# A change to a kernel

A Trainium2 kernel in Tile. Each change is traced through the code before it is run; then its result is given, and at the end why.

## The inputs

From the reference program:

~~~python
D_MODEL = 2048
BATCH = 1
SEQ = 1024
DEPTH = 1
DEC_BATCH = 1
DEC_SEQ = 512
PAST_LEN = 128
N_META = 16
MIX_WIDTH = D_MODEL
F_GROUPS = 4
F_GROUP_DIM = 128
F_WIDTH = F_GROUPS * F_GROUP_DIM
MLA_HEADS = 8
Q_LORA = 768
KV_LORA = 512
QK_NOPE = 128
QK_ROPE = 64
V_HEAD = 128
MLA_WIDTH = MLA_HEADS * V_HEAD
ROPE_THETA = 10000.0
DIFF_HEADS = 4
DIFF_QK = 64
DIFF_V = 2 * DIFF_QK
DIFF_WIDTH = DIFF_HEADS * DIFF_V
REL_BUCKETS = 32
REL_MAX_DIST = 128
Q_BLOCK = 128
NORM_EPS = 1e-6
IN_SIZES = [F_WIDTH, Q_LORA, KV_LORA, QK_ROPE,
            DIFF_HEADS * 2 * DIFF_QK, DIFF_HEADS * 2 * DIFF_QK, DIFF_WIDTH, MIX_WIDTH]
IN_WIDTH = sum(IN_SIZES)
IN_SPLITS = [int(v) for v in np.cumsum(IN_SIZES[:-1])]
kernel_name = 'hybrid_fnet_mla_diffattn_encoder'
_drawn_inputs = setup_inputs
def setup_inputs(seed: int = 0) -> dict:
    key = jax.random.key(seed)
    ks = jax.random.split(key, 20)
    nrm = jax.random.normal
    f32 = jnp.float32
    return {
        'x_prompt': nrm(ks[0], (BATCH, SEQ, D_MODEL), f32),
        'x_sample': nrm(ks[1], (DEC_BATCH, DEC_SEQ, D_MODEL), f32),
        'meta_tokens': nrm(ks[2], (N_META, D_MODEL), f32),
        'rel_bias': 0.1 * nrm(ks[3], (REL_BUCKETS, DIFF_HEADS), f32),
        'final_norm': 1.0 + 0.01 * nrm(ks[4], (D_MODEL,), f32),
        'norm_w': 1.0 + 0.01 * nrm(ks[5], (DEPTH, D_MODEL), f32),
        'w_in': nrm(ks[6], (DEPTH, D_MODEL, IN_WIDTH), f32) * D_MODEL ** -0.5,
        'w_fmix': nrm(ks[7], (DEPTH, F_GROUPS, F_GROUP_DIM, F_GROUP_DIM), f32) * F_GROUP_DIM ** -0.5,
        'q_norm': 1.0 + 0.01 * nrm(ks[8], (DEPTH, Q_LORA), f32),
        'w_uq': nrm(ks[9], (DEPTH, Q_LORA, MLA_HEADS * (QK_NOPE + QK_ROPE)), f32) * Q_LORA ** -0.5,
        'kv_norm': 1.0 + 0.01 * nrm(ks[10], (DEPTH, KV_LORA), f32),
        'w_ukv': nrm(ks[11], (DEPTH, KV_LORA, MLA_HEADS * (QK_NOPE + V_HEAD)), f32) * KV_LORA ** -0.5,
        'lam_q1': 0.1 * nrm(ks[12], (DEPTH, DIFF_QK), f32),
        'lam_k1': 0.1 * nrm(ks[13], (DEPTH, DIFF_QK), f32),
        'lam_q2': 0.1 * nrm(ks[14], (DEPTH, DIFF_QK), f32),
        'lam_k2': 0.1 * nrm(ks[15], (DEPTH, DIFF_QK), f32),
        'diff_norm': 1.0 + 0.01 * nrm(ks[16], (DEPTH, DIFF_V), f32),
        'w_o': nrm(ks[17], (DEPTH, MIX_WIDTH, D_MODEL), f32) * MIX_WIDTH ** -0.5,
    }
def setup_inputs(seed=0):
    import zlib
    import numpy as np
    out = dict(_drawn_inputs(seed))
    spreads = {}
    factors = {'rel_bias': 12.562,
     'final_norm': 187.014,
     'norm_w': 8.0,
     'q_norm': 28.314,
     'kv_norm': 30.299,
     'lam_q1': 3.529,
     'lam_q2': 200.0,
     'diff_norm': 200.0}
    for name, (base, spread) in spreads.items():
        noise = np.random.default_rng([zlib.crc32(name.encode()), seed]).standard_normal(out[name].shape)
        drawn = base * np.exp(spread * noise) if base else spread * noise
        out[name] = __import__('jax').numpy.asarray(drawn.astype(out[name].dtype))
    for name, factor in factors.items():
        out[name] = (out[name] * factor).astype(out[name].dtype)
    return out
~~~

## The kernel

This version passes the check below. Parts that the changes do not touch are left out, as marked.

~~~python
import math
from contextlib import ExitStack
import numpy as np
import concourse.bass as bass
from concourse import mybir
from concourse.masks import make_identity
F32 = mybir.dt.float32
F32R = mybir.dt.float32r
AF = mybir.ActivationFunctionType
ALU = mybir.AluOpType
AX = mybir.AxisListType
PSUM = bass.MemoryType.PSUM
DRAM = bass.MemoryType.DRAM
P = 128
D = 2048
NM = 16
KD = D // P
MLA_H = 8
DIFF_H = 4
MLA_SCALE = 1.0 / math.sqrt(192.0)
LAM_INIT = 0.2
NDELTA = 2064
DELTA0 = -1039
KINDS = [("cq", 6, False), ("ckv", 4, True), ("kr", 1, True), ("uf", 4, True),
# ... lines 25 to 30 left out
NBLK = _n
class Group:
    def __init__(self, i, s, nq, meta, chunk, nchunk, sc, fr, fch, fw, early, pebufs, btbufs):
        self.early = early
        self.pebufs, self.btbufs = pebufs, btbufs
# ... lines 36 to 41 left out
        self.fr, self.fch, self.fw = fr, fch, fw
        self.half = s // 2
G1 = Group(0, 1040, 1024, True, 126, 8, [(0, 0, 346), (512, 346, 346), (1024, 692, 348)], 105, 5, 260, 2, 5, 1)
G2 = Group(1, 528, 512, False, 124, 4, [(0, 0, 264), (512, 264, 264)], 89, 3, 264, 1, 5, 2)
class K:
    def __init__(self, tc, ins, outs):
        self.tc = tc
        self.nc = tc.nc
        self.ins = ins
        self.outs = outs
        self.scr = [{}, {}]
        self.uid = 0
# ... lines 54 to 56 left out
    def t(self, pool, shape, tag, dt=F32, bufs=None):
        kw = {} if bufs is None else {"bufs": bufs}
        return pool.tile(shape, dt, tag=tag, name=self.nm(tag), **kw)
    def split(self, hi, lo, src, scale=None):
        nc = self.nc
        if scale is None:
            nc.scalar.copy(hi, src)
            nc.vector.tensor_tensor(lo, src, hi.bitcast(F32), ALU.subtract)
        else:
            nc.scalar.activation(hi, src, AF.Copy, scale=scale)
            nc.vector.scalar_tensor_tensor(lo, src, scale, hi.bitcast(F32), ALU.mult, ALU.subtract)
    def rms_cols(self, sp, pp, acc, n, denom, eps):
        nc = self.nc
        ch = 104 if n == 1040 else 128
        m = n // ch
        ps = self.t(pp, [P, 512], "T")
        for c in range(m):
            nc.tensor.matmul(ps[0:ch, c:c + 1], acc[:, c * ch:(c + 1) * ch], self.ones, start=True, stop=True)
        v = self.t(sp, [P, 16], "rc", bufs=4)
        nc.vector.tensor_scalar(v[0:ch, 0:m], ps[0:ch, 0:m], 1.0 / denom, eps, ALU.mult, ALU.add)
        r = self.t(sp, [P, 16], "rc", bufs=4)
        nc.gpsimd.tensor_tensor(r[0:ch, 0:m], v[0:ch, 0:m], self.mhalf[0:ch, 0:m], ALU.pow)
        return r, ch, m
    def rms_rows(self, pp, cols, rb):
        nc = self.nc
        r, ch, m = cols
        for c0 in range(0, m, 4):
            k = min(4, m - c0)
            pb = self.t(pp, [P, 512], "T")
            for c in range(k):
                nc.tensor.transpose(pb[:, c * ch:(c + 1) * ch],
                                    r[0:ch, c0 + c:c0 + c + 1].broadcast_to([ch, P]), self.ident[0:ch, 0:ch])
            nc.scalar.copy(rb[:, c0 * ch:(c0 + k) * ch], pb[:, 0:k * ch])
# ... lines 90 to 111 left out
        ls = self.t(cp, [P, 2], "ls")
# ... lines 113 to 119 left out
    def scratch(self, dp):
        for g in (G1, G2):
# ... lines 122 to 132 left out
            for b in range(16):
                s["y", b] = self.t(dp, [P, g.nq], f"y{b}_{g.i}")
        self.bvec = self.t(dp, [DIFF_H, NDELTA], "bvec")
    def w_order(self):
        out = []
        def block(name, b, step, nk):
            return [(self.ins[name][b], k0, step) for k0 in range(0, nk, step)]
        for g in (G1, G2):
            ups = [p for b in range(12) for p in block("wuq", b, 3, 6)] + [p for b in range(16) for p in block("wukv", b, 4, 4)]
            first = [block("win", b, 4, KD) for b in range(g.early)]
            ins = [p for ps in zip(*first) for p in ps]
            ins += [p for b in range(g.early, NBLK) for p in block("win", b, 4, KD)]
            out += ins + ups
        for _ in range(3):
            out += [p for b in range(16) for p in block("wo", b, 4, KD)]
        return out
    def next_w(self):
        nc = self.nc
        while len(self.w_ready) < 3 and self.w_next < len(self.w_list):
            src, k0, n = self.w_list[self.w_next]
            self.w_next += 1
            wr = self.t(self.wp, [P, 4, P], "wr")
            wh = self.t(self.wp, [P, 4, P], "wh", F32R)
            wl = self.t(self.wp, [P, 4, P], "wl", F32R)
            nc.sync.dma_start(wr[:, 0:n, :], src[:, k0:k0 + n, :])
            self.split(wh[:, 0:n, :], wl[:, 0:n, :], wr[:, 0:n, :])
            self.w_ready.append((wh, wl, k0, n))
        return self.w_ready.pop(0)
    def piece(self, w, accs, xh, xl, off, nk):
        wh, wl, k0, n = w
        for kk in range(n):
            k = k0 + kk
            for ip, (ww, x) in enumerate(((wh, xh), (wh, xl), (wl, xh))):
                for ps, c, m in accs:
                    self.nc.tensor.matmul(ps, ww[:, kk, :], x[k][:, off + c:off + c + m],
                                          start=(k == 0 and ip == 0), stop=(k == nk - 1 and ip == 2))
            yield 3 * sum(m for _, _, m in accs) / 2400.0
    def accs(self, pp, n):
        cuts = [(0, 348), (348, 346), (694, 346)] if n == 1040 else [(c, 512) for c in range(0, n, 512)]
        return [(self.t(pp, [P, 512], "A")[:, 0:m], c, m) for c, m in cuts]
    def project(self, accs, xh, xl, off, nk, step):
        for _ in range(0, nk, step):
            yield from self.piece(self.next_w(), accs, xh, xl, off, nk)
    def evac(self, dst, lst, rb, off):
        nc = self.nc
        for ps, c, n in lst:
            nc.vector.tensor_tensor(dst[:, c:c + n], ps, rb[:, off + c:off + c + n], ALU.mult)
    def inproj_load(self, g, xp, sp, pp):
        nc = self.nc
        n = 1040 if g.meta else 512
        t0 = 0 if g.meta else 1040
        xh, xl = [None] * KD, [None] * KD
        for k in reversed(range(KD)):
            xh[k] = self.t(xp, [P, n], f"xh{k}", F32R, 1)
            xl[k] = self.t(xp, [P, n], f"xl{k}", F32R, 1)
        acc = self.t(sp, [P, n], "ssq", bufs=1)
        rb = self.t(sp, [P, n], "rb", bufs=1)
        firsts = [self.accs(pp, g.nq) for _ in range(g.early)]
        def load(k):
            xr = self.t(sp, [P, n], "stage")
            nc.sync.dma_start(xr, self.ins["xt"][k * P:(k + 1) * P, t0:t0 + n])
            self.split(xh[k], xl[k], xr, self.g_in[:, k:k + 1])
            if k == 0:
                nc.scalar.activation(acc, xr, AF.Square)
            else:
                sq = self.t(sp, [P, n], "tmp")
                nc.scalar.activation(sq, xr, AF.Square)
                (nc.vector if k % 2 else nc.gpsimd).tensor_tensor(acc, acc, sq, ALU.add)
        def run():
            for k0 in range(0, KD, 4):
                ws = []
                for k in range(k0, k0 + 4):
                    load(k)
                if g.meta:
                    ws = [self.next_w() for _ in range(g.early)]
                    its = [self.piece(w, f, xh, xl, NM, KD) for w, f in zip(ws, firsts)]
                    for costs in zip(*its):
                        yield sum(costs)
                else:
                    yield from self.piece(self.next_w(), firsts[0], xh, xl, 0, KD)
        return (xh, xl, rb, firsts, acc), run()
    def inproj(self, g, loaded, sp, pp, hook=None):
# ... lines 215 to 217 left out
        xh, xl, rb, firsts, acc = loaded
        later = []
        blocks = [(name, b, cnt, m) for name, cnt, m in KINDS for b in range(cnt)]
        waiting = [(blk, f) for blk, f in zip(blocks, firsts)]
        sacc = None
        def finish(blk, lst):
# ... lines 224 to 229 left out
            if name in ("cq", "ckv"):
# ... lines 231 to 238 left out
                if b == cnt - 1:
# ... lines 240 to 242 left out
                    def rows():
                        r2 = self.t(sp, [P, n], "rb2", bufs=1)
                        self.rms_rows(pp, cols[0], r2)
                        s["r", name] = self.t(self.dp, [P, nn], f"r{name}_{g.i}")
                        nc.sync.dma_start(s["r", name], r2[:, 0:nn])
                    later.append((3, rows))
            elif name == "gate":
                th = self.t(sp, [P, n], "tmp")
                nc.scalar.activation(th[:, 0:nn], st[:, 0:nn], AF.Tanh, scale=0.5)
                nc.vector.scalar_tensor_tensor(th[:, 0:nn], th[:, 0:nn], 1.0, st[:, 0:nn], ALU.add, ALU.mult)
                nc.sync.dma_start(s[name, b], th[:, 0:nn])
            elif name == "kr":
                rt = self.rope_tab(sp, nn, 0 if g.meta else NM)
                ro = self.rope(sp, st, nn, n, rt)
                nc.sync.dma_start(s[name, b], ro[:, 0:nn])
            else:
                nc.sync.dma_start(s[name, b], st[:, 0:nn])
        cols0 = self.rms_cols(sp, pp, acc, n, float(D), 1e-6)
        ready = False
        for blk in blocks[len(firsts):]:
            name, b, cnt, m = blk
            if name == "uf" and b == 0 and hook:
                later.append((1, hook))
            lst = self.accs(pp, n if m else g.nq)
            first = True
            for c in self.project(lst, xh, xl, NM if (g.meta and not m) else 0, KD, 4):
                yield c
                if not ready and not first:
                    self.rms_rows(pp, cols0, rb)
                    for w in waiting:
                        finish(*w)
                    ready = True
                first = False
            finish(blk, lst)
            for i, (d, f) in enumerate(later):
                if d == 1:
                    f()
            later = [(d - 1, f) for d, f in later if d > 1]
        while later:
            for d, f in later:
                if d == 1:
                    f()
            later = [(d - 1, f) for d, f in later if d > 1]
    def rope_tab(self, sp, n, pos0):
        tabs = []
        for j in range(2):
            tb = self.t(sp, [P, n], f"rope{j}", bufs=1)
            self.nc.sync.dma_start(tb, self.ins["rope"][:, j, pos0:pos0 + n])
            tabs.append(tb)
        return tabs
    def rope(self, sp, a, nn, n, tabs):
        nc = self.nc
        sw = self.t(sp, [P, n], "tmp")
        for i, j in enumerate((32, 0, 96, 64)):
            nc.scalar.copy(sw[32 * i:32 * i + 32, 0:nn], a[j:j + 32, 0:nn])
        nc.vector.tensor_tensor(sw[:, 0:nn], sw[:, 0:nn], tabs[1], ALU.mult)
        ro = self.t(sp, [P, n], "tmp")
        nc.vector.tensor_tensor(ro[:, 0:nn], a[:, 0:nn], tabs[0], ALU.mult)
        nc.vector.tensor_tensor(ro[:, 0:nn], ro[:, 0:nn], sw[:, 0:nn], ALU.add)
        return ro
    def upproj_load(self, g, name, xp, sp):
        nc = self.nc
        isq = name == "cq"
        kk, nn, gam = (6, g.nq, self.g_q) if isq else (4, 1040 if g.meta else 512, self.g_kv)
        hs, ls = [], []
        for k in range(kk):
            raw = self.t(sp, [P, nn], "stage")
            nc.sync.dma_start(raw, self.scr[g.i][name, k])
            hi = self.t(xp, [P, nn], f"uh{name}{k}", F32R, 1)
            lo = self.t(xp, [P, nn], f"ul{name}{k}", F32R, 1)
            self.split(hi, lo, raw, gam[:, k:k + 1])
            hs.append(hi)
            ls.append(lo)
        return hs, ls
    def upproj(self, g, name, loaded, sp, pp):
        nc = self.nc
        s = self.scr[g.i]
        isq = name == "cq"
        kk, nn = (6, g.nq) if isq else (4, 1040 if g.meta else 512)
        hs, ls = loaded
        rb = self.t(sp, [P, nn], "rb", bufs=1)
        nc.sync.dma_start(rb, s["r", name])
        if isq:
            tabs = self.rope_tab(sp, nn, NM)
        for b in range(12 if isq else 16):
            ws = [self.next_w() for _ in range(2 if isq else 1)]
            st = self.t(sp, [P, nn], "stage")
            for c, m in ([(0, 348), (348, 346), (694, 346)] if nn == 1040 else [(c, 512) for c in range(0, nn, 512)]):
                acc = [(self.t(pp, [P, 512], "A")[:, 0:m], c, m)]
                for w in ws:
                    yield from self.piece(w, acc, hs, ls, 0, kk)
                self.evac(st, acc, rb, 0)
            if not isq:
                nc.sync.dma_start(s["vm" if b % 2 else "kn", b // 2], st)
            elif b < 8:
                nc.sync.dma_start(s["qn", b], st)
            else:
                nc.sync.dma_start(s["qr", b - 8], self.rope(sp, st, nn, nn, tabs))
    def load_keys(self, dst, g, name, b, rows=None):
        nc = self.nc
        parts = [(0, 0, 0, 1040)] if g.meta else [(0, 0, 0, 16), (1, 16, 0, 512)]
# ... lines 344 to 350 left out
    def fourier(self, g, sp, pp, gap):
# ... lines 352 to 354 left out
        S = g.s
        R = g.fr * g.fch
# ... lines 357 to 359 left out
        cs = self.t(sp, [P, 2, P], "cs", bufs=1)
        nc.sync.dma_start(cs, self.ins["dft"])
        loads = []
        def load(gi):
            u = self.t(sp, [P, S], "fu")
            self.load_keys(u, g, "uf", gi)
            wm = self.t(sp, [P, P], "fw")
            nc.sync.dma_start(wm, self.ins["wfmix"][gi])
            gt = self.t(sp, [P, g.nq], "fg")
            nc.sync.dma_start(gt, s["gate", gi])
            loads.append((u, wm, gt))
        load(0)
        for j in range(2):
            tb = self.t(sp, [g.fr, g.fch, 2, h], f"ft{j}", F32R, 1)
            nc.gpsimd.dma_start(tb, ft[j])
            tabs.append(tb)
        yield gap
        def prep(gi):
            u, wm, gt = loads[gi]
            ab_ps = self.t(pp, [P, 512], "T")
            for j in range(2):
                nc.tensor.matmul(ab_ps[:, j * P:(j + 1) * P], cs[:, j, :], wm, start=True, stop=True)
            ab = self.t(sp, [P, 2, P], "fab")
            nc.scalar.activation(ab, ab_ps[:, 0:256].rearrange("p (a b) -> p a b", a=2), AF.Copy, scale=norm)
# ... lines 384 to 397 left out
            for j in range(2):
                zh = self.t(sp, [g.fr, g.fch, P], f"fzh{j}", F32R)
                zl = self.t(sp, [g.fr, g.fch, P], f"fzl{j}", F32R)
                for c0 in range(0, g.fch, 4):
                    k = min(4, g.fch - c0)
                    ps = self.t(pp, [P, 512], "T")
                    for c in range(k):
                        nc.tensor.matmul(ps[0:g.fr, c * P:(c + 1) * P], xs[j][:, (c0 + c) * g.fr:(c0 + c + 1) * g.fr],
                                         ab[:, j, :], start=True, stop=True)
                    self.split(zh[:, c0:c0 + k, :], zl[:, c0:c0 + k, :],
                               ps[0:g.fr, 0:k * P].rearrange("p (a b) -> p a b", a=k))
                    yield gap / 2
                zs.append((zh, zl))
            return zs, gt
        def post(gi, zs, gt):
            ys = [self.t(sp, [P, h], f"fy{j}", bufs=1) for j in range(2)]
            for q in range(0, h, g.fw):
                yp = self.t(pp, [P, 1536], "S")
                for j, (zh, zl) in enumerate(zs):
                    o = yp[:, 512 * j:512 * j + g.fw]
                    for c in range(g.fch):
                        for ip, (z, hl) in enumerate(((zh, 0), (zh, 1), (zl, 0))):
                            nc.tensor.matmul(o, z[:, c, :], tabs[j][:, c, hl, q:q + g.fw],
                                             start=(c == 0 and ip == 0), stop=(c == g.fch - 1 and ip == 2))
                    nc.scalar.copy(ys[j][:, q:q + g.fw], o)
                yield gap
            yt = self.t(sp, [P, g.nq], "fyt", bufs=1)
            n1 = h - NM + 1
            nc.vector.tensor_tensor(yt[:, 0:n1], ys[0][:, NM - 1:h], ys[1][:, NM - 1:h], ALU.subtract)
            nc.vector.tensor_tensor(yt[:, g.nq - 1:n1 - 1:-1], ys[0][:, 0:h - 1], ys[1][:, 0:h - 1], ALU.add)
            nc.vector.tensor_tensor(yt, yt, gt, ALU.mult)
            nc.sync.dma_start(s["y", gi], yt)
        cur = yield from prep(0)
        for gi in range(4):
            if gi < 3:
                load(gi + 1)
                nxt = yield from prep(gi + 1)
            yield from post(gi, *cur)
            cur = nxt
    def values(self, g, ap, pp, raw, gap):
        nc = self.nc
        v96 = self.t(ap, [P, 3, 32], "v96", bufs=1)
        nc.vector.tensor_copy(v96, raw[:, 0:32].unsqueeze(1).broadcast_to([P, 3, 32]))
        vh = self.t(ap, [g.kc, g.nkc, P], "vh", F32R)
        vl = self.t(ap, [g.kc, g.nkc, P], "vl", F32R)
        vt = self.t(ap, [96, P], "vt", F32R)
        for c0 in range(0, g.nkc, 4):
            ps = self.t(pp, [P, 4, P], "T")
            for c in range(4):
                a = 32 + (c0 + c) * g.kc
                nc.tensor.transpose(ps[0:g.kc, c, :], raw[:, a:a + g.kc], self.ident)
            self.split(vh[:, c0:c0 + 4, :], vl[:, c0:c0 + 4, :], ps[0:g.kc])
            yield gap
        ps = self.t(pp, [P, 4, P], "T")
        nc.tensor.transpose(ps[0:96, 0, :], v96.rearrange("p a b -> p (a b)"), self.ident)
        nc.scalar.copy(vt, ps[0:96, 0, :])
        nc.vector.tensor_tensor(vt[32:64], ps[32:64, 0, :], vt[32:64].bitcast(F32), ALU.subtract)
        yield gap
        return vh, vl, vt
# ... lines 457 to 467 left out
    def mla_ops(self, g, ap, pp):
        nc = self.nc
        s = self.scr[g.i]
        S = g.s
        st0 = {}
        def init():
            raw = self.t(ap, [P, S], "raw")
            self.load_keys(raw, g, "kr", 0)
            kr = self.t(ap, [P, S], "kr", F32R, 1)
            nc.scalar.copy(kr, raw)
            nc.vector.tensor_tensor(kr[64:128], raw[64:128], kr[64:128].bitcast(F32), ALU.subtract)
            st0["kr"] = kr
        def kload(h):
            raw = self.t(ap, [P, S], "raw")
            self.load_keys(raw, g, "kn", h)
            return raw
        def ksplit(raw):
            kh = self.t(ap, [P, S], "kh", F32R)
            kl = self.t(ap, [P, S], "kl", F32R)
            self.split(kh, kl, raw)
            return kh, kl
        def queries(h, q0):
            qraw = self.t(ap, [P, 2, 256], "qraw", bufs=1)
            nc.sync.dma_start(qraw[:, 0, :], s["qn", h][:, q0:q0 + 256])
            r0 = 64 * (h % 2)
            for j in range(2):
                nc.sync.dma_start(qraw[64 * j:64 * j + 64, 1, :], s["qr", h // 2][r0:r0 + 64, q0:q0 + 256])
            qh = self.t(ap, [P, 2, 256], "qh", F32R)
            ql = self.t(ap, [P, 2, 256], "ql", F32R)
            self.split(qh, ql, qraw)
            gt = self.t(ap, [P, 256], "gt")
            nc.sync.dma_start(gt, s["gate", 4 + h][:, q0:q0 + 256])
            return qh, ql, gt
        def scores(ks, q, q0, j, gap):
            kh, kl = ks
            qh, ql, _ = q
            kr = st0["kr"]
            sl = slice(j * P, (j + 1) * P)
            ps = self.t(pp, [P, 1536], "S")
            passes = [(qh[:, 0, sl], kh), (qh[:, 0, sl], kl), (ql[:, 0, sl], kh), (qh[:, 1, sl], kr), (ql[:, 1, sl], kr)]
            for ip, (qq, k) in enumerate(passes):
                for c, k0, n in g.sc:
                    nc.tensor.matmul(ps[:, c:c + n], qq, k[:, k0:k0 + n], start=(ip == 0), stop=(ip == 4))
            st = self.t(ap, [P, 5], "st", bufs=4)
            pe = self.t(ap, [P, S], "pe", bufs=4)
            self.scores_out(g, pe, ps, self.zero.broadcast_to([P, S]), st[:, 0:1], st[:, 4:5])
            nc.gpsimd.tensor_scalar(st[:, 1:2], st[:, 0:1], -MLA_SCALE, 0.0, ALU.mult, ALU.add)
            nc.scalar.activation(pe, pe, AF.Exp, bias=st[:, 1:2], scale=MLA_SCALE, accum_out=st[:, 2:3])
            nc.vector.reciprocal(st[:, 3:4], st[:, 2:3])
            p96 = self.t(ap, [P, 3, 32], "p96", bufs=4)
            nc.gpsimd.tensor_scalar(p96, pe[:, 0:32].unsqueeze(1).broadcast_to([P, 3, 32]),
                                    st[:, 3:4], 0.5, ALU.mult, ALU.mult)
            nc.gpsimd.tensor_scalar(pe[:, 32:S], pe[:, 32:S], st[:, 3:4], 0.5, ALU.mult, ALU.mult)
            yield gap
            return pe, p96
        def out(h, q0, o, q):
            yt = self.t(ap, [P, 256], "yt")
            nc.vector.tensor_tensor(yt, o, q[2], ALU.mult)
            nc.sync.dma_start(s["y", 4 + h][:, q0:q0 + 256], yt)
            return None
        def vload(h):
            raw = self.t(ap, [P, S], "raw")
            self.load_keys(raw, g, "vm", h)
            return raw
        return MLA_H, False, init, kload, ksplit, vload, queries, scores, out, None, None
    def diff_ops(self, g, ap, pp):
        nc = self.nc
        s = self.scr[g.i]
        S = g.s
        width = S + g.nq - P
        def init():
            pass
        def kload(h):
            bt = self.t(ap, [P, width], "bt", bufs=g.btbufs)
            base = self.bvec[h:h + 1, 0:1]
            src = bass.AP(base.tensor, base.offset - g.nq - 15 - DELTA0, [[1, P], [1, width]])
            nc.sync.dma_start(bt, src)
            raws = []
            for sub in range(2):
                raw = self.t(ap, [P, S], "raw")
                self.load_keys(raw, g, "kd", h, 64 * sub)
                raws.append(raw)
            return bt, raws
        def ksplit(kl):
            bt, raws = kl
            ks = []
            for sub in range(2):
                k2 = self.t(ap, [P, S], f"kd{sub}", F32R, 1)
                nc.scalar.copy(k2, raws[sub])
                nc.vector.tensor_tensor(k2[64:128], raws[sub][64:128], k2[64:128].bitcast(F32), ALU.subtract)
                ks.append(k2)
            return ks, bt
        def vload(h):
            raw = self.t(ap, [P, S], "raw")
            self.load_keys(raw, g, "vd", h)
            return raw
        def queries(h, q0):
            qraw = self.t(ap, [P, 2, 256], "qraw", bufs=1)
            for sub in range(2):
                for j in range(2):
                    nc.sync.dma_start(qraw[64 * j:64 * j + 64, sub, :],
                                      s["qd", h][64 * sub:64 * sub + 64, q0:q0 + 256])
            qh = self.t(ap, [P, 2, 256], "qh", F32R)
            ql = self.t(ap, [P, 2, 256], "ql", F32R)
            self.split(qh, ql, qraw[:, :, ::-1])
            gt = self.t(ap, [P, 256], "gt")
            nc.sync.dma_start(gt, s["gate", 12 + h][:, q0:q0 + 256])
            return qh, ql, gt
        def scores(kk, q, q0, j, gap):
            ks, bt = kk
            qh, ql, _ = q
# ... lines 579 to 603 left out
            return pes[1], p96
        def out(h, q0, o, q):
            sq = self.t(ap, [P, 256], "sq", bufs=1)
            nc.scalar.activation(sq, o, AF.Square)
# ... lines 608 to 610 left out
        def out2(a):
            h, q0, sq, og = a
            return h, q0, og, self.rms_cols(ap, pp, sq, 256, 128.0, 1e-5)
        def out3(a):
            h, q0, og, cols = a
            rb = self.t(ap, [P, 256], "rbd", bufs=1)
            self.rms_rows(pp, cols, rb)
            yt = self.t(ap, [P, 256], "yt")
            nc.vector.tensor_tensor(yt[:, ::-1], og, rb, ALU.mult)
            nc.sync.dma_start(s["y", 12 + h][:, q0:q0 + 256], yt)
        return DIFF_H, True, init, kload, ksplit, vload, queries, scores, out, out2, out3
    def attention(self, g, ap, pp, ops, gap):
        nc = self.nc
        heads, late, init, kload, ksplit, vload, queries, scores, out, out2, out3 = ops
        units = [(h, q0) for h in range(heads) for q0 in range(0, g.nq, 256)]
        per = g.nq // 256
        init()
        kraw = kload(0)
        ks = ksplit(kraw)
        v = yield from self.values(g, ap, pp, vload(0), gap)
        q = queries(*units[0])
        ph = pl = pt = None
        pend = None
        o2 = o3 = None
        def transposes(pn, j):
            for c0 in range(0, g.nkc, 4):
                ps = self.t(pp, [P, 4, P], "T")
                for c in range(4):
                    a = 32 + (c0 + c) * g.kc
                    nc.tensor.transpose(ps[0:g.kc, c, :], pn[0][:, a:a + g.kc], self.ident)
                sl = slice(j * P, (j + 1) * P)
                self.split(ph[:, c0:c0 + 4, sl], pl[:, c0:c0 + 4, sl], ps[0:g.kc])
        def tails(pns):
            ps = self.t(pp, [P, 4, P], "T")
            for j in range(2):
                nc.tensor.transpose(ps[0:96, j, :], pns[j][1].rearrange("p a b -> p (a b)"), self.ident)
            pt2 = pt.rearrange("p (a b) -> p a b", a=2)
            nc.scalar.copy(pt2, ps[0:96, 0:2, :])
            nc.vector.tensor_tensor(pt2[64:96], ps[64:96, 0:2, :], pt2[64:96].bitcast(F32), ALU.subtract)
        def weighted(v, o):
            vh, vl, vt = v
            for c in range(g.nkc):
                nc.tensor.matmul(o, vh[:, c, :], ph[:, c, :], start=(c == 0), stop=False)
                nc.tensor.matmul(o, vh[:, c, :], pl[:, c, :], start=False, stop=False)
                nc.tensor.matmul(o, vl[:, c, :], ph[:, c, :], start=False, stop=False)
            nc.tensor.matmul(o, vt, pt, start=False, stop=True)
        def finish(pend):
            nonlocal o2
            o = self.t(pp, [P, 512], "V")[:, 0:256]
            weighted(pend["v"], o)
            r = out(pend["h"], pend["q0"], o, pend["q"])
            if out2:
                o2 = r
        for iu, (h, q0) in enumerate(units + [(None, None)]):
            last = h is None
            pns = []
            for j in range(2):
                if not last:
                    pns.append((yield from scores(ks, q, q0, j, gap)))
                    if j == 1 and (iu + 1) % per == 0 and iu + 1 < len(units):
                        if late:
                            kraw = kload(h + 1)
                        nks = ksplit(kraw)
                if j == 0 and o3:
                    out3(o3)
                    o3 = None
                if j == 0 and pend:
                    transposes(pend["pn"], 1)
                    yield gap
                    tails(pend["pns"])
                    yield gap
                    if last:
                        finish(pend)
                        yield gap
                if j == 1:
                    if pend and not last:
                        finish(pend)
                        yield gap
                    if not last:
                        ph = self.t(ap, [g.kc, g.nkc, 256], "ph", F32R, 1)
                        pl = self.t(ap, [g.kc, g.nkc, 256], "pl", F32R, 1)
                        pt = self.t(ap, [96, 256], "pt", F32R, 1)
                        transposes(pns[0], 0)
                        yield gap
                    if o2:
                        o3 = out2(o2)
                        o2 = None
                    if last and o3:
                        yield 2 * gap
                        out3(o3)
                if j == 0 and not last and iu % per == per - 2 and iu + 2 < len(units):
                    nv = yield from self.values(g, ap, pp, vload(h + 1), gap / 2)
                    if not late:
                        kraw = kload(h + 1)
                if j == 0 and iu + 1 < len(units):
                    nq = queries(*units[iu + 1])
            if not last:
                pend = {"pn": pns[1], "pns": pns, "h": h, "q0": q0, "q": q, "v": v}
                if iu + 1 < len(units):
                    q = nq
                    if (iu + 1) % per == 0:
                        ks, v = nks, nv
    def bias_vectors(self, sp, pp):
        nc = self.nc
        rb = self.t(sp, [32, DIFF_H], "relb", bufs=1)
        nc.sync.dma_start(rb, self.ins["relb"])
        for c in range(4):
            oh = self.t(sp, [32, 516], "oh")
            nc.sync.dma_start(oh, self.ins["onehot"][:, c * 516:(c + 1) * 516])
            st = self.t(sp, [DIFF_H, 516], "bv")
            for c2 in range(2):
                ps = self.t(pp, [P, 512], "T")
                nc.tensor.matmul(ps[0:DIFF_H, 0:258], rb, oh[:, c2 * 258:(c2 + 1) * 258], start=True, stop=True)
                nc.scalar.copy(st[:, c2 * 258:(c2 + 1) * 258], ps[0:DIFF_H, 0:258])
            nc.sync.dma_start(self.bvec[:, c * 516:(c + 1) * 516], st)
    def outproj_load(self, g, c0, yp, sp):
        nc = self.nc
        yh = [self.t(yp, [P, 512], f"yh{e}", F32R, 1) for e in range(16)]
        yl = [self.t(yp, [P, 512], f"yl{e}", F32R, 1) for e in range(16)]
        for e in range(16):
            raw = self.t(sp, [P, 512], "stage")
            nc.sync.dma_start(raw, self.scr[g.i]["y", e][:, c0:c0 + 512])
            self.split(yh[e], yl[e], raw)
        return yh, yl
    def outproj(self, g, c0, loaded, rp, sp, pp):
        nc = self.nc
        x0 = NM + c0 if g.meta else 1040
        yh, yl = loaded
        ssq = self.t(sp, [P, 512], "ssq", bufs=1)
        res = []
        for d in range(16):
            r = self.t(rp, [P, 512], f"res{d}", bufs=1)
            nc.sync.dma_start(r, self.ins["xt"][d * P:(d + 1) * P, x0:x0 + 512])
            acc = self.accs(pp, 512)
            yield from self.project(acc, yh, yl, 0, KD, 4)
            nc.vector.tensor_tensor(r, r, acc[0][0], ALU.add)
            if d == 0:
                nc.scalar.activation(ssq, r, AF.Square)
            else:
                sq = self.t(sp, [P, 512], "tmp")
                nc.scalar.activation(sq, r, AF.Square)
                nc.vector.tensor_tensor(ssq, ssq, sq, ALU.add)
            nc.scalar.activation(r, r, AF.Copy, scale=self.g_out[:, d:d + 1])
            res.append(r)
        return res, ssq
    def outproj_end(self, g, c0, done, sp, pp):
        nc = self.nc
        res, ssq = done
        cols = self.rms_cols(sp, pp, ssq, 512, float(D), 1e-6)
        yield 0.0
        rb = self.t(sp, [P, 512], "rb", bufs=1)
        self.rms_rows(pp, cols, rb)
        for d in range(16):
            eng = nc.gpsimd if d % 3 == 1 else nc.vector
            eng.tensor_tensor(res[d], res[d], rb, ALU.mult)
            nc.sync.dma_start(self.outs[g.i][d * P:(d + 1) * P, c0:c0 + 512], res[d])
    def run(self):
        with self.tc.manual_schedule(engines={mybir.EngineType.PE}):
            self.run_all()
    def run_all(self):
        tc = self.tc
        def pool(name, bufs=2, right=False, **kw):
            if right:
                kw["side"] = "right"
            return tc.tile_pool(name=name, bufs=bufs, reuse_waits="tile", **kw)
        def drain(gen):
            for _ in gen:
                pass
        self.w_list, self.w_next, self.w_ready = self.w_order(), 0, []
        with ExitStack() as es:
            self.dp = es.enter_context(tc.tile_pool(name="dram", bufs=1, space=DRAM))
            self.consts(es.enter_context(pool("const", 1)))
            self.scratch(self.dp)
            self.wp = es.enter_context(pool("w", 3, True))
            with tc.tile_pool(name="ps1", bufs=6, space=PSUM) as pa, tc.tile_pool(name="ps1t", bufs=2, space=PSUM) as pt:
                pp = Both(pa, pt)
                with pool("s1", 2, True) as sp, pool("x1", 1, True) as xp:
                    ld, gen = self.inproj_load(G1, xp, sp, pp)
                    drain(gen)
                    drain(self.inproj(G1, ld, sp, pp, lambda: self.bias_vectors(sp, pp)))
            ps = es.enter_context(tc.tile_pool(name="ps2", bufs=1, space=PSUM))
            pst = es.enter_context(tc.tile_pool(name="ps2t", bufs=2, space=PSUM))
            pp = Both(ps, pst)
            pa = Both(es.enter_context(tc.tile_pool(name="ps2a", bufs=2, space=PSUM)), pst)
            sp = es.enter_context(pool("s2", 2, True))
            attend = lambda g, ops, ap, gap: self.attention(g, ap, pp, ops(g, ap, pp), gap)
            with pool("x2", 1, True) as xp:
                with pool("s1b", 2, True) as s1:
                    for name in ("cq", "ckv"):
                        with pool("x1" + name, 1, True) as xq:
                            drain(self.upproj(G1, name, self.upproj_load(G1, name, xq, s1), s1, pa))
                ld, gen = self.inproj_load(G2, xp, sp, pa)
                fill = Chain([gen, self.inproj(G2, ld, sp, pa)])
                with pool("d1", 2) as ap:
                    fill.merge(attend(G1, self.diff_ops, ap, GAPS[0]))
                with pool("f1", 2) as ap:
                    fill.merge(self.fourier(G1, ap, pp, GAPS[1]))
                with pool("m1", 2) as ap:
                    fill.merge(attend(G1, self.mla_ops, ap, GAPS[2]))
                fill.rest()
            with pool("x2q", 1, True) as xq:
                uq = self.upproj_load(G2, "cq", xq, sp)
                uk = self.upproj_load(G2, "ckv", xq, sp)
                fill = Chain([self.upproj(G2, "cq", uq, sp, pa), self.upproj(G2, "ckv", uk, sp, pa)])
                with pool("d2", 2) as ap:
                    fill.merge(attend(G2, self.diff_ops, ap, GAPS[3]))
                with pool("f2", 2) as ap:
                    fill.merge(self.fourier(G2, ap, pp, GAPS[4]))
                fill.rest()
            with pool("y", 1, True) as yp:
                y0 = self.outproj_load(G1, 0, yp, sp)
                fill = Chain([self.outproj(G1, 0, y0, yp, sp, pa)])
                with pool("m2", 2) as ap:
                    fill.merge(attend(G2, self.mla_ops, ap, GAPS[5]))
                with pool("yl", 1) as yp2:
                    y1 = self.outproj_load(G1, 512, yp2, sp)
                    fill.rest()
                    e0 = self.outproj_end(G1, 0, fill.value, sp, pa)
                    y2 = self.outproj_load(G2, 0, yp, sp)
                    gen = Chain([self.outproj(G1, 512, y1, yp, sp, pa)])
                    gen.some(2.0)
                    drain(e0)
                    gen.rest()
                    e1 = self.outproj_end(G1, 512, gen.value, sp, pa)
                    gen = Chain([self.outproj(G2, 0, y2, yp, sp, pa)])
                    gen.some(2.0)
                    drain(e1)
                    gen.rest()
                    drain(self.outproj_end(G2, 0, gen.value, sp, pa))
GAPS = (1.45, 2.0, 0.9, 1.0, 2.0, 1.0)
class Both:
    def __init__(self, a, b):
        self.a, self.b = a, b
    def tile(self, shape, dt, tag, name, **kw):
        return (self.b if tag == "T" else self.a).tile(shape, dt, tag=tag, name=name, **kw)
class Chain:
    def __init__(self, gens):
        self.gens = list(gens)
        self.debt = 0.0
        self.value = None
    def some(self, t):
        self.debt += t
        while self.debt > 0 and self.gens:
            try:
                self.debt -= next(self.gens[0])
            except StopIteration as e:
                self.value = e.value
                self.gens.pop(0)
    def merge(self, gen):
        for gap in gen:
            self.some(gap)
    def rest(self):
        while self.gens:
            self.some(1.0)
        self.debt = 0.0
# ... lines 866 to 869 left out
    hi = r.view(np.float32)
# ... lines 871 to 903 left out
    meta, xp, xs = (np.asarray(i[k]) for k in ("meta_tokens", "x_prompt", "x_sample"))
# ... lines 905 to 926 left out
def build(shapes):
# ... lines 928 to 930 left out
    ins = {k: nc.dram_tensor(f"in_{k}_dram", s, F32, kind="ExternalInput").ap() for k, s in shapes.items()}
    outs = [nc.dram_tensor(f"out_{n}_dram", s, F32, kind="ExternalOutput").ap()
# ... lines 933 to 943 left out
~~~

## The check

Each version is built for the chip and then run in the instruction-level simulator with its race detector on. The run must end, and the outputs must be finite and agree with the reference within bounds. A version can fail by a data race, a semaphore race, a deadlock, NaN or inf, wrong values, a read of memory that it has not written, or a refusal by the build. The simulator fills memory that was never written with NaN and refuses most reads of bytes that still belong to an earlier tile. Tile gives a tile its slot at its first write; tiles of one tag take their slots in the order in which the code first writes them, while other ready work may be reordered; a deadlock over slots is found when the kernel is built. The race detector takes semaphore waits and drains, with what follows from them, as order. Queue order serves between TensorE's matmuls and transposes, except in the row-tile case below; on another engine it does not order a compute instruction's write after an earlier compute instruction's read, whatever the distance. It also counts as data races, when nothing orders them, two engines on one PSUM bank and 32-partition quadrant, reads included; two matmuls from different row tiles of one tiling mode into one bank and quadrant; and two Pool instructions in which different Q7 cores both read or both write the same 16 partitions, the cores being counted from each operand's start partition. A wait on an engine's compute instruction covers its earlier compute instructions. Most reads of SBUF or PSUM bytes last written under another tensor's name are refused, padding included.

## Change 1, to the kernel above

~~~diff
--- before.py
+++ after.py
@@ -146,7 +146,7 @@
         for _ in range(3):
             out += [p for b in range(16) for p in block("wo", b, 4, KD)]
         return out
-    def next_w(self):
+    def fetch_w(self):
         nc = self.nc
         while len(self.w_ready) < 3 and self.w_next < len(self.w_list):
             src, k0, n = self.w_list[self.w_next]
@@ -157,6 +157,8 @@
             nc.sync.dma_start(wr[:, 0:n, :], src[:, k0:k0 + n, :])
             self.split(wh[:, 0:n, :], wl[:, 0:n, :], wr[:, 0:n, :])
             self.w_ready.append((wh, wl, k0, n))
+    def next_w(self):
+        self.fetch_w()
         return self.w_ready.pop(0)
     def piece(self, w, accs, xh, xl, off, nk):
         wh, wl, k0, n = w
@@ -259,10 +261,11 @@
                 nc.sync.dma_start(s[name, b], st[:, 0:nn])
         cols0 = self.rms_cols(sp, pp, acc, n, float(D), 1e-6)
         ready = False
+        hooked = None
         for blk in blocks[len(firsts):]:
             name, b, cnt, m = blk
             if name == "uf" and b == 0 and hook:
-                later.append((1, hook))
+                hooked = hook()
             lst = self.accs(pp, n if m else g.nq)
             first = True
             for c in self.project(lst, xh, xl, NM if (g.meta and not m) else 0, KD, 4):
@@ -274,7 +277,9 @@
                     ready = True
                 first = False
             finish(blk, lst)
-            for i, (d, f) in enumerate(later):
+            if hooked:
+                next(hooked, None)
+            for d, f in later:
                 if d == 1:
                     f()
             later = [(d - 1, f) for d, f in later if d > 1]
@@ -300,19 +305,19 @@
         nc.vector.tensor_tensor(ro[:, 0:nn], a[:, 0:nn], tabs[0], ALU.mult)
         nc.vector.tensor_tensor(ro[:, 0:nn], ro[:, 0:nn], sw[:, 0:nn], ALU.add)
         return ro
-    def upproj_load(self, g, name, xp, sp):
+    def upproj_load(self, g, name, xps, sp):
         nc = self.nc
         isq = name == "cq"
         kk, nn, gam = (6, g.nq, self.g_q) if isq else (4, 1040 if g.meta else 512, self.g_kv)
-        hs, ls = [], []
+        hs, ls = [None] * kk, [None] * kk
+        for k in reversed(range(kk)):
+            xp = xps[min(k // 3, len(xps) - 1)]
+            hs[k] = self.t(xp, [P, nn], f"uh{name}{k}", F32R, 1)
+            ls[k] = self.t(xp, [P, nn], f"ul{name}{k}", F32R, 1)
         for k in range(kk):
             raw = self.t(sp, [P, nn], "stage")
             nc.sync.dma_start(raw, self.scr[g.i][name, k])
-            hi = self.t(xp, [P, nn], f"uh{name}{k}", F32R, 1)
-            lo = self.t(xp, [P, nn], f"ul{name}{k}", F32R, 1)
-            self.split(hi, lo, raw, gam[:, k:k + 1])
-            hs.append(hi)
-            ls.append(lo)
+            self.split(hs[k], ls[k], raw, gam[:, k:k + 1])
         return hs, ls
     def upproj(self, g, name, loaded, sp, pp):
         nc = self.nc
@@ -373,7 +378,7 @@
             tb = self.t(sp, [g.fr, g.fch, 2, h], f"ft{j}", F32R, 1)
             nc.gpsimd.dma_start(tb, ft[j])
             tabs.append(tb)
-        yield gap
+        yield START
         def prep(gi):
             u, wm, gt = loads[gi]
             ab_ps = self.t(pp, [P, 512], "T")
@@ -419,7 +424,8 @@
                         for ip, (z, hl) in enumerate(((zh, 0), (zh, 1), (zl, 0))):
                             nc.tensor.matmul(o, z[:, c, :], tabs[j][:, c, hl, q:q + g.fw],
                                              start=(c == 0 and ip == 0), stop=(c == g.fch - 1 and ip == 2))
-                    nc.scalar.copy(ys[j][:, q:q + g.fw], o)
+                for j in range(2):
+                    nc.scalar.copy(ys[j][:, q:q + g.fw], yp[:, 512 * j:512 * j + g.fw])
                 yield gap
             yt = self.t(sp, [P, g.nq], "fyt", bufs=1)
             n1 = h - NM + 1
@@ -624,11 +630,14 @@
         heads, late, init, kload, ksplit, vload, queries, scores, out, out2, out3 = ops
         units = [(h, q0) for h in range(heads) for q0 in range(0, g.nq, 256)]
         per = g.nq // 256
+        gs, gt, gp = gap
         init()
+        vraw = vload(0)
         kraw = kload(0)
         ks = ksplit(kraw)
-        v = yield from self.values(g, ap, pp, vload(0), gap)
         q = queries(*units[0])
+        yield START
+        v = yield from self.values(g, ap, pp, vraw, gt)
         ph = pl = pt = None
         pend = None
         o2 = o3 = None
@@ -666,42 +675,45 @@
             pns = []
             for j in range(2):
                 if not last:
-                    pns.append((yield from scores(ks, q, q0, j, gap)))
+                    pns.append((yield from scores(ks, q, q0, j, gs)))
                     if j == 1 and (iu + 1) % per == 0 and iu + 1 < len(units):
                         if late:
                             kraw = kload(h + 1)
                         nks = ksplit(kraw)
-                if j == 0 and o3:
-                    out3(o3)
-                    o3 = None
                 if j == 0 and pend:
                     transposes(pend["pn"], 1)
-                    yield gap
+                    yield gt
                     tails(pend["pns"])
-                    yield gap
+                    if o3:
+                        out3(o3)
+                        o3 = None
+                    yield gp
                     if last:
                         finish(pend)
-                        yield gap
+                        yield gp
                 if j == 1:
                     if pend and not last:
                         finish(pend)
-                        yield gap
+                        yield gp
                     if not last:
                         ph = self.t(ap, [g.kc, g.nkc, 256], "ph", F32R, 1)
                         pl = self.t(ap, [g.kc, g.nkc, 256], "pl", F32R, 1)
                         pt = self.t(ap, [96, 256], "pt", F32R, 1)
                         transposes(pns[0], 0)
-                        yield gap
+                        yield gt
                     if o2:
                         o3 = out2(o2)
                         o2 = None
                     if last and o3:
-                        yield 2 * gap
+                        yield 3.0
                         out3(o3)
-                if j == 0 and not last and iu % per == per - 2 and iu + 2 < len(units):
-                    nv = yield from self.values(g, ap, pp, vload(h + 1), gap / 2)
-                    if not late:
-                        kraw = kload(h + 1)
+                if j == 0 and not last and iu + per < len(units):
+                    if iu % per == per - 2:
+                        vraw = vload(h + 1)
+                    if iu % per == per - 1:
+                        nv = yield from self.values(g, ap, pp, vraw, gt)
+                        if not late:
+                            kraw = kload(h + 1)
                 if j == 0 and iu + 1 < len(units):
                     nq = queries(*units[iu + 1])
             if not last:
@@ -714,15 +726,18 @@
         nc = self.nc
         rb = self.t(sp, [32, DIFF_H], "relb", bufs=1)
         nc.sync.dma_start(rb, self.ins["relb"])
-        for c in range(4):
-            oh = self.t(sp, [32, 516], "oh")
-            nc.sync.dma_start(oh, self.ins["onehot"][:, c * 516:(c + 1) * 516])
-            st = self.t(sp, [DIFF_H, 516], "bv")
-            for c2 in range(2):
-                ps = self.t(pp, [P, 512], "T")
-                nc.tensor.matmul(ps[0:DIFF_H, 0:258], rb, oh[:, c2 * 258:(c2 + 1) * 258], start=True, stop=True)
-                nc.scalar.copy(st[:, c2 * 258:(c2 + 1) * 258], ps[0:DIFF_H, 0:258])
-            nc.sync.dma_start(self.bvec[:, c * 516:(c + 1) * 516], st)
+        oh = self.t(sp, [32, NDELTA], "oh", bufs=1)
+        nc.sync.dma_start(oh, self.ins["onehot"])
+        def run():
+            for c in range(0, NDELTA, 516):
+                st = self.t(sp, [DIFF_H, 516], "bv")
+                for c2 in (0, 258):
+                    ps = self.t(pp, [P, 512], "T")
+                    nc.tensor.matmul(ps[0:DIFF_H, 0:258], rb, oh[:, c + c2:c + c2 + 258], start=True, stop=True)
+                    nc.scalar.copy(st[:, c2:c2 + 258], ps[0:DIFF_H, 0:258])
+                nc.sync.dma_start(self.bvec[:, c:c + 516], st)
+                yield
+        return run()
     def outproj_load(self, g, c0, yp, sp):
         nc = self.nc
         yh = [self.t(yp, [P, 512], f"yh{e}", F32R, 1) for e in range(16)]
@@ -756,14 +771,16 @@
     def outproj_end(self, g, c0, done, sp, pp):
         nc = self.nc
         res, ssq = done
+        yield 4.0
         cols = self.rms_cols(sp, pp, ssq, 512, float(D), 1e-6)
-        yield 0.0
+        yield 3.0
         rb = self.t(sp, [P, 512], "rb", bufs=1)
         self.rms_rows(pp, cols, rb)
         for d in range(16):
             eng = nc.gpsimd if d % 3 == 1 else nc.vector
             eng.tensor_tensor(res[d], res[d], rb, ALU.mult)
             nc.sync.dma_start(self.outs[g.i][d * P:(d + 1) * P, c0:c0 + 512], res[d])
+            yield 2.0
     def run(self):
         with self.tc.manual_schedule(engines={mybir.EngineType.PE}):
             self.run_all()
@@ -777,7 +794,7 @@
             for _ in gen:
                 pass
         self.w_list, self.w_next, self.w_ready = self.w_order(), 0, []
-        with ExitStack() as es:
+        with ExitStack() as es, ExitStack() as es2:
             self.dp = es.enter_context(tc.tile_pool(name="dram", bufs=1, space=DRAM))
             self.consts(es.enter_context(pool("const", 1)))
             self.scratch(self.dp)
@@ -785,6 +802,7 @@
             with tc.tile_pool(name="ps1", bufs=6, space=PSUM) as pa, tc.tile_pool(name="ps1t", bufs=2, space=PSUM) as pt:
                 pp = Both(pa, pt)
                 with pool("s1", 2, True) as sp, pool("x1", 1, True) as xp:
+                    self.fetch_w()
                     ld, gen = self.inproj_load(G1, xp, sp, pp)
                     drain(gen)
                     drain(self.inproj(G1, ld, sp, pp, lambda: self.bias_vectors(sp, pp)))
@@ -795,10 +813,14 @@
             sp = es.enter_context(pool("s2", 2, True))
             attend = lambda g, ops, ap, gap: self.attention(g, ap, pp, ops(g, ap, pp), gap)
             with pool("x2", 1, True) as xp:
-                with pool("s1b", 2, True) as s1:
-                    for name in ("cq", "ckv"):
-                        with pool("x1" + name, 1, True) as xq:
-                            drain(self.upproj(G1, name, self.upproj_load(G1, name, xq, s1), s1, pa))
+                with pool("s1b", 2) as s1:
+                    with pool("x1k", 1, True) as xk:
+                        with pool("x1q", 1, True) as xq:
+                            uq = self.upproj_load(G1, "cq", [xq], s1)
+                            drain(self.upproj(G1, "cq", uq, s1, pa))
+                        with pool("x1k3", 1, True) as xk3:
+                            uk = self.upproj_load(G1, "ckv", [xk, xk3], s1)
+                            drain(self.upproj(G1, "ckv", uk, s1, pa))
                 ld, gen = self.inproj_load(G2, xp, sp, pa)
                 fill = Chain([gen, self.inproj(G2, ld, sp, pa)])
                 with pool("d1", 2) as ap:
@@ -807,37 +829,37 @@
                     fill.merge(self.fourier(G1, ap, pp, GAPS[1]))
                 with pool("m1", 2) as ap:
                     fill.merge(attend(G1, self.mla_ops, ap, GAPS[2]))
+                xq = es2.enter_context(pool("x2q", 1))
+                uq = self.upproj_load(G2, "cq", [xq], sp)
+                uk = self.upproj_load(G2, "ckv", [xq], sp)
                 fill.rest()
-            with pool("x2q", 1, True) as xq:
-                uq = self.upproj_load(G2, "cq", xq, sp)
-                uk = self.upproj_load(G2, "ckv", xq, sp)
-                fill = Chain([self.upproj(G2, "cq", uq, sp, pa), self.upproj(G2, "ckv", uk, sp, pa)])
-                with pool("d2", 2) as ap:
-                    fill.merge(attend(G2, self.diff_ops, ap, GAPS[3]))
-                with pool("f2", 2) as ap:
-                    fill.merge(self.fourier(G2, ap, pp, GAPS[4]))
-                fill.rest()
+            fill = Chain([self.upproj(G2, "cq", uq, sp, pa), self.upproj(G2, "ckv", uk, sp, pa)])
+            with pool("d2", 2) as ap:
+                fill.merge(attend(G2, self.diff_ops, ap, GAPS[3]))
+            fill.rest()
+            es2.close()
             with pool("y", 1, True) as yp:
                 y0 = self.outproj_load(G1, 0, yp, sp)
                 fill = Chain([self.outproj(G1, 0, y0, yp, sp, pa)])
+                with pool("f2", 2) as ap:
+                    fill.merge(self.fourier(G2, ap, pp, GAPS[4]))
                 with pool("m2", 2) as ap:
                     fill.merge(attend(G2, self.mla_ops, ap, GAPS[5]))
                 with pool("yl", 1) as yp2:
                     y1 = self.outproj_load(G1, 512, yp2, sp)
                     fill.rest()
-                    e0 = self.outproj_end(G1, 0, fill.value, sp, pa)
+                    end = self.outproj_end(G1, 0, fill.value, sp, pa)
                     y2 = self.outproj_load(G2, 0, yp, sp)
-                    gen = Chain([self.outproj(G1, 512, y1, yp, sp, pa)])
-                    gen.some(2.0)
-                    drain(e0)
-                    gen.rest()
-                    e1 = self.outproj_end(G1, 512, gen.value, sp, pa)
-                    gen = Chain([self.outproj(G2, 0, y2, yp, sp, pa)])
-                    gen.some(2.0)
-                    drain(e1)
-                    gen.rest()
-                    drain(self.outproj_end(G2, 0, gen.value, sp, pa))
-GAPS = (1.45, 2.0, 0.9, 1.0, 2.0, 1.0)
+                    fill = Chain([self.outproj(G1, 512, y1, yp, sp, pa)])
+                    fill.merge(end)
+                    fill.rest()
+                    end = self.outproj_end(G1, 512, fill.value, sp, pa)
+                    fill = Chain([self.outproj(G2, 0, y2, yp, sp, pa)])
+                    fill.merge(end)
+                    fill.rest()
+                    drain(self.outproj_end(G2, 0, fill.value, sp, pa))
+START = 12.0
+GAPS = ((2.0, 1.5, 0.8), 2.0, (1.2, 1.6, 0.8), (1.5, 1.2, 0.8), 2.0, (1.2, 1.2, 0.8))
 class Both:
     def __init__(self, a, b):
         self.a, self.b = a, b
~~~

### Trace

1. The hunks in order.
 - `next_w` splits into `fetch_w` plus a pop. Tags wr/wh/wl, 3 slots each.
 - `inproj`: `hooked = hook()` at uf block 0, then `next(hooked, None)` after each `finish`.
 - `upproj_load`: takes a list of pools and makes its tiles before the loads.
 - `fourier`: `yield START`; both copies of S follow both matmul groups.
 - `attention`: gap triple, `vraw` loaded first, `values` moved to unit per-1, `out3` moved after `tails`.
 - `bias_vectors`: one `oh` of [32,2064], then a generator.
 - `outproj_end`: yields 4.0, 3.0 and 2.0 per block.
 - `run_all`: early `fetch_w`; s1b on the left; pools x1k, x1q, x1k3; x2q on the left in `es2`; f2 under y; ends merged. GAPS becomes triples.

2. Weights. The early `fetch_w` loads pieces 0 to 2. The first `next_w` fetches none and pops, and the second fetches piece 3, whose wh needs piece 0's slot. Could that block? Piece 0's matmuls need x[0..3], loaded without any w slot. The old code also had three pieces fetched when the first one was popped. The list order is untouched: G1 in, G1 up, G2 in, G2 up, wo three times, and the fills still consume it in that order (G2 cq/ckv finish before wo begins). This closes.

3. Bias vectors. `hook()` loads relb and all of oh. The generator runs c = 0, 516, 1032, 1548; the last slice ends at 1548+258+258 = 2064. Four `next` calls follow uf0, uf1, uf2, uf3 if KINDS continues from uf with its four blocks; many blocks follow in any case (16 gates). So all of bvec is written before `drain` returns and diff reads it. For G2 `hook` is None, `hooked` stays None. T tiles are written and copied out within one step. Closes.

4. Space in s1/x1, in bytes: x1 32×4160 = 133120; w 3×3×2048 = 18432; ssq, rb, rb2 12480; stage and tmp 16640; rope 8320; oh 8256; bv 4128; relb and rc about 300. That is about 201700 of about 212,800. Roughly 11 KB is left for constants, of which the named ones are small (ident 512, gains under 200). Consts are partly left out.

5. Space in the G1 up-projection: w 18432; s2 at n=512: ssq, rb, rb2 6144, stage and tmp 8192, rope 4096 = 18432, rc 256; x2 32×2048 = 65536; x1k 6×4160 = 24960; x1q 12×4096 = 49152; s1b: stage 8320, rb 4160, rope 8192, tmp 8192 = 28864. The sum is 205632, leaving about 7,200 for constants. The largest printed constants come to about 1 KB, so it should fit, with the hidden ones unknown. In the ckv phase x1k3 (8320) replaces x1q.

6. `upproj_load` indices. cq: `xps=[xq]`, `min(k//3,0)=0`. ckv: k=0..2 go to xk, k=3 to xk3. xk3 takes the right-side space of xq, whose readers are cq matmuls, all earlier in PE order. The tiles are distinct tags, so making them in reverse has no effect on slot order; each hi/lo is written by `split` before `piece` reads it.

7. Start of diff attention. "raw" has 2 slots: vraw is #1, kload's two are #2 and #3. Does #3 close a cycle? At worst #3 waits for the readers of vraw, which are `values`: a DVE copy and PE transposes. Those need vraw, ident and T slots, not #3. On PE, before them, stands 12 µs of fill, needing G2 x tiles and weights only. The scores, which need kd1 from #3, follow `values` on PE. Other engines may take other ready work, so no cycle. For mla: kr #1, vraw #2, kraw #3 waits for kr's copy and subtract. Closes.

8. Unit loop, G1, per=4, diff with 16 units. At iu=2, `2+4<16` loads v(1); at iu=3 `values` runs, then at j=1 kload(1) takes two raws, the second waiting for `values`, already placed. At iu=11, 15<16 gives head 3; at iu=12..15 nothing. `nv` exists when `(iu+1)%per==0` with iu+1<16. G2, per=2: iu=0 loads, iu=1 computes; iu=5: 7<8 gives head 3. vh has 2 slots: v(h-1) ended at the first unit of h, before v(h+1) at its last unit. Mla kload sits at unit per-1, j=0, and ksplit at j=1. Good.

9. `out3` after `tails`. o3 is set at j=1 of unit u, used at u+1 j=0, where `pend` is always set. In the last trip: out3, then finish sets o2, j=1 makes o3, then out3. None is lost. sq and og are renewed only by the next `finish`. The local `gt` in `attention` is a float; the gate tiles are locals of other closures.

10. Fourier copies. j=0 writes bank 0 of S, j=1 bank 1; both copies follow. The next q's tile S has one slot and waits for them. No bank is shared at once.

11. G2 up-projection loads before `fill.rest()`. Are cq and ckv written by then? They are the first 10 blocks, about 10.24 µs of cost each, about 102 plus 10 for the load. Diff G1 alone yields at least 16×(2×2.0+2×1.5+2×0.8) = 138, mla 32×(2.4+3.2+1.6) = 230, fourier more. So all ten `finish` calls precede these reads in the trace. `s["r",…]` is read in `upproj`, after `rest`. x2q on the left takes m1's space, whose last users are already placed.

12. Pool nesting. x2 (right) closes while x2q (left) stays open. Each side remains a stack: left const, x2q, d2; right w, s2, x2. The `side` argument makes this plausible; d2 closes before `es2.close()`, and both G2 up-projections are at rest by then.

13. f2 under y. y0 reads only G1's y, complete after m1. Space: y with res 98304, w and s2 37120, f2 about 45 KB with prep partly hidden; well inside.

14. Merged ends. New res0's DMA waits for old res0's output, which waits for `rms_rows` on PE. How many matmuls stand before it? 7 µs, about 11 of d=0's 16 steps at 0.64. All of these write d=0's one A tile, so none waits for an evacuation that needs the new res0. The new ssq waits for `rms_cols`, earlier on PE. Later multiplies need no PE work. No cycle. `fill.value` is evaluated before `fill` is rebound.

15. Weighing: no fault was found. The riskiest new access is the third raw tile ahead of `values`, closed by `v = yield from self.values(g, ap, pp, vraw, gt)` preceding every `scores`. Next come the 7 KB margin of step 5 and the crossed pool lifetimes. The forecast is a pass.

Verdict before the run: it passes the check (chance of passing: 86 in 100).

### Result

The version passed the check.

## Why change 1 passed

A near version deadlocked:

~~~text
DeadlockException: Deadlock detected!
Tile oh_477_2366 (needed by I-2369, InstTensorCopy from kernel.py::737) is waiting for a slot of tag 'oh' of pool 's1' (bufs=1); all of that tag's slots are held by oh_460_2188.
Tile T_517_2744 (needed by I-2745, InstMatmult from kernel.py::736) is waiting for a slot of tag 'T' of pool 'ps1t' (bufs=2); all of that tag's slots are held by T_478_2367, T_500_2565.
Tile wh_525_2793 (needed by I-2796, InstTensorCopy from kernel.py::63) is waiting for a slot of tag 'wh' of pool 'w' (bufs=3); all of that tag's slots are held by wh_511_2656, wh_514_2698, wh_522_2751.
[cut]
~~~

From that version to this one:

~~~diff
--- before.py
+++ after.py
@@ -730,12 +730,12 @@
         nc.sync.dma_start(oh, self.ins["onehot"])
         def run():
-            st = self.t(sp, [DIFF_H, NDELTA], "oh", bufs=1)
             for c in range(0, NDELTA, 516):
-                for c2 in (c, c + 258):
+                st = self.t(sp, [DIFF_H, 516], "bv")
+                for c2 in (0, 258):
                     ps = self.t(pp, [P, 512], "T")
-                    nc.tensor.matmul(ps[0:DIFF_H, 0:258], rb, oh[:, c2:c2 + 258], start=True, stop=True)
+                    nc.tensor.matmul(ps[0:DIFF_H, 0:258], rb, oh[:, c + c2:c + c2 + 258], start=True, stop=True)
                     nc.scalar.copy(st[:, c2:c2 + 258], ps[0:DIFF_H, 0:258])
-                    yield
-            nc.sync.dma_start(self.bvec, st)
+                nc.sync.dma_start(self.bvec[:, c:c + 516], st)
+                yield
         return run()
     def outproj_load(self, g, c0, yp, sp):
~~~

The place most easily broken is `bias_vectors`. `oh` has one slot (`bufs=1`) and stays live until its eighth and last matmul has read it. Each result therefore needs storage that does not wait for `oh`. `st = self.t(sp, [DIFF_H, 516], "bv")` supplies it: "bv" is another tag, with the two slots of `s1`. The first copy can run, its T bank is freed, and the PE goes on. A third `st` waits only for the first one's copies and its DMA to `bvec`, none of which needs a later matmul.

The near version wrote its result into a second tile of tag "oh". Its first write, the copy after the first matmul, needed the slot that `oh` would give up only after the eighth matmul. The message shows this: oh_477_2366, needed by a TensorCopy, waits for oh_460_2188. T_478_2367, likely that copy's source, never frees, so with T_500_2565 it fills both T slots, and a later matmul stops on T_517_2744. PE order then holds back the remaining `oh` matmuls. The wh wait is likely a consequence.

The deciding rule, that one tag shares its `bufs` slots and a slot is taken at first write, comes from the stated check and the message.

On a chip. No chip run of this version is shown, and a pass in the simulator leaves that open.

The trace in hindsight. The forecast was right. Step 3 covers the deciding code, but only its slices, its number of `next` calls and the T tiles; it never asks whether `st` can get a slot while `oh` is live. The near run puts the danger there, while step 15 ranks the third raw tile first.

One count is false. Step 11: "about 102 plus 10 for the load". Block 0 runs inside the load, so ten blocks at 10.24 come to 102.4 in all; its conclusion stands. Step 7 is too narrow in saying that the 12 µs of fill need "G2 x tiles and weights only": the load is 16 steps of 0.64, or 10.24, so the fill also reaches the matmuls of `rms_cols` on `acc` and the transposes of `rms_rows`, which need T slots. None of these needs a raw tile, so its conclusion stands too.

The recounted space sums of steps 4 and 5 hold. The pass settles their doubt about hidden constants and the crossed pool lifetimes of step 12. Steps 4, 5 and 13 rested partly on left-out lines, and step 12 on a guess about `side`.

To carry over. When a bulk-loaded operand gets a one-slot tag and its matmuls are spread over a generator, check that the tile receiving their results has a tag whose slot does not wait for the last of those matmuls.
